# A change to a kernel

A Trainium2 kernel in Tile. Each change is traced through the code before it is run; then its result is given, and at the end why.

## The inputs

From the reference program:

~~~python
D_MODEL = 1024
BATCH = 1
SEQ = 512
DEPTH = 1
CHUNK = 64
D_MIX = D_MODEL
ATTN_HEADS = 8
ATTN_KV_HEADS = 2
HEAD_DIM = 64
ATTN_GROUP = ATTN_HEADS // ATTN_KV_HEADS
WINDOW = 128
WIN_CHUNKS = WINDOW // CHUNK
BAND = (WIN_CHUNKS + 1) * CHUNK
D_ATTN = ATTN_HEADS * HEAD_DIM
D_KV = ATTN_KV_HEADS * HEAD_DIM
POOL_WINDOWS = (2, 4, 8, 16)
POOL_GROUPS = len(POOL_WINDOWS)
D_POOL = D_MIX - D_ATTN
POOL_GROUP_DIM = D_POOL // POOL_GROUPS
D_IN = D_ATTN + 2 * D_KV + D_POOL
REL_BUCKETS = 32
REL_MAX_DIST = 128
PEER_KEYS = 128
PEER_EXPERTS = PEER_KEYS * PEER_KEYS
PEER_HEADS = 8
PEER_TOPK = 16
PEER_QDIM = 256
PEER_HALF = PEER_QDIM // 2
PEER_TOKEN_BLOCK = 128
EPS = 1e-6
NEG_INF = -1e30
DEPTH_2 = 2
GRID_W = 64
CTX_LEN = 256
N_MIXERS = 4
NORM_EPS = 1e-6
ROPE_THETA = 10000.0
BLOCK = 128
NEG_INF_2 = -1e30
DIFF_HEADS = D_MODEL // (2 * HEAD_DIM)
DIFF_V_DIM = 2 * HEAD_DIM
DIFF_QK_WIDTH = 2 * DIFF_HEADS * HEAD_DIM
DIFF_V_WIDTH = DIFF_HEADS * DIFF_V_DIM
def setup_inputs(seed=0):
    out = dict(first_inputs(seed))
    for name, value in second_inputs(seed + 1).items():
        if name != "x":
            out[name + "_2"] = value
    return out
def setup_inputs(seed=0):
    import zlib
    import numpy as np
    out = dict(_drawn_inputs(seed))
    spreads = {}
    factors = {'norm1_g': 4.196,
     'q_norm_g': 8.0,
     'k_norm_g': 8.0,
     'attn_sinks': 8.0,
     'pool_scale': 4.859,
     'norm2_g': 49.881,
     'norm2_2': 10.149,
     'diff_q_norm_2': 8.0,
     'diff_k_norm_2': 8.0,
     'diff_lam_q1_2': 64.0,
     'diff_lam_k1_2': 64.0,
     'diff_lam_q2_2': 200.0,
     'diff_lam_k2_2': 8.0,
     'diff_subln_2': 40.296,
     'rel_bias': 3.129,
     'sc_w_in_2': 3.597,
     'sc_conv_w_2': 3.606,
     'sc_w_out_2': 3.606}
    for name, (base, spread) in spreads.items():
        noise = np.random.default_rng([zlib.crc32(name.encode()), seed]).standard_normal(out[name].shape)
        drawn = base * np.exp(spread * noise) if base else spread * noise
        out[name] = jnp.asarray(drawn.astype(out[name].dtype))
    for name, factor in factors.items():
        out[name] = (out[name] * factor).astype(out[name].dtype)
    return out
~~~

## The kernel

This version passes the check below. Parts that the changes do not touch are left out, as marked.

~~~python
import math
from contextlib import ExitStack, contextmanager
from functools import partial
import numpy as np
import concourse.bass as bass
import concourse.tile as tile
from concourse import mybir
from concourse._compat import with_exitstack
from concourse.masks import make_identity
F32 = mybir.dt.float32
F32R = mybir.dt.float32r
F16 = mybir.dt.float16
U32 = mybir.dt.uint32
I32 = mybir.dt.int32
AF = mybir.ActivationFunctionType
ALU = mybir.AluOpType
AX = mybir.AxisListType
PSUM = bass.MemoryType.PSUM
DRAM = bass.MemoryType.DRAM
P = 128
D = 1024
KT = 8
T = 512
NT = 4
CTX = 256
EPS = 1e-6
NEG = -1e30
LAM_INIT = 0.8 - 0.6 * math.exp(-0.3 * 0)
SQRT_MAX = 1.8446742e19
FF = 2816
FKT = FF // P
TB = 16
NG = 64
HALVES = ((0, 256), (256, T))
ND = T - NG
NB = ND // TB
NACT = 10
NSP = 32
NPRE = 10
NPH = 8
PMB = 4
CROWS = [(0, 1, 16), (1, 2, 8), (2, 3, 5), (3, 4, 4), (4, 5, 3), (5, 8, 2), (8, 16, 1)]
COFF = [0, 16, 24, 29, 33, 36, 38, 40] + list(range(42, 50))
NCAND = 50
GS = 16384.0
VEC = {}
def _vec_layout():
    at = 0
    for name, n in (
        ("norm1_g", 8), ("norm2_g", 8), ("n1_0", 8), ("n1_1", 8), ("n2_0", 8), ("n2_1", 8),
        ("ada_b", 96), ("pool_scale", 4), ("qn", 1), ("kn", 1), ("dqn", 1), ("dkn", 1),
        ("subln", 1), ("conv", 24),
    ):
        VEC[name] = (at, n)
        at += n
    return at
NVEC = _vec_layout()
@with_exitstack
def decoder_kernel(ctx: ExitStack, tc: tile.TileContext, I, out):
    nc = tc.nc
    V, A, G, PE = nc.vector, nc.scalar, nc.gpsimd, nc.tensor
    const = ctx.enter_context(tc.tile_pool(name="const", bufs=1))
    res = ctx.enter_context(tc.tile_pool(name="res", bufs=1))
    wp = ctx.enter_context(tc.tile_pool(name="wp", bufs=4))
    scr = ctx.enter_context(tc.tile_pool(name="scr", bufs=4))
    sm = ctx.enter_context(tc.tile_pool(name="sm", bufs=4))
    mmp = ctx.enter_context(tc.tile_pool(name="mmp", bufs=2, space=PSUM))
    aux = [None, 0]
    drp = ctx.enter_context(tc.tile_pool(name="drp", bufs=1, space=DRAM))
    ident = const.tile([P, P], F32, name="ident")
    make_identity(nc, ident)
    ones = const.tile([P, P], F32, name="ones")
    V.memset(ones, 1.0)
    ident16 = const.tile([P, P], F16, name="ident16")
    V.tensor_copy(ident16, ident)
    mhalf = const.tile([P, 8], F32, name="mhalf")
    V.memset(mhalf, -0.5)
    vec = const.tile([P, NVEC], F32, name="vec")
    nc.sync.dma_start(vec, I["vec"])
    sel = const.tile([P, 8, 16], F32, name="sel")
    nc.gpsimd.dma_start(sel, I["sel"])
    def vc(name, j=0):
        return vec[:, VEC[name][0] + j:VEC[name][0] + j + 1]
    x = res.tile([P, KT, T], F32, name="x")
    for j in range(KT):
        nc.sync.dma_start(x[:, j], I["x"][:, j])
    hi = res.tile([P, KT, T], F32R, name="hi")
    lo = res.tile([P, KT, T], F32R, name="lo")
    acc = res.tile([P, T], F32, name="acc")
    turn = [0]
    def mm_tile(name="mm"):
        turn[0] += 1
        if aux[0] is not None and turn[0] % (aux[1] // 2 + 1):
            return aux[0].tile([P, T], F32, tag="ax", name=name)
        return mmp.tile([P, T], F32, tag="mm", name=name)
    ax_tile = mm_tile
    @contextmanager
    def aux_pool(name, bufs=6):
        with tc.tile_pool(name=name, bufs=bufs, space=PSUM) as p:
            aux[:] = p, bufs
            yield
            aux[0] = None
    def load_w(src, n=8, pool_lo=False):
        raw = wp.tile([P, 8, P], F32, tag="raw", name="raw", bufs=3)
        wh = wp.tile([P, 8, P], F32R, tag="wh", name="wh")
        wl = wp.tile([P, 8, P], F32R, tag="wl", name="wl")
        nc.sync.dma_start(raw[:, :n], src)
        A.activation(wh[:, :n], raw[:, :n], AF.Copy)
        (G if pool_lo else V).tensor_tensor(wl[:, :n], raw[:, :n], wh[:, :n].bitcast(F32), ALU.subtract)
        return wh, wl
    def mm3(ps, w, xh, xl, n=8, n0=0, start=True, stop=True):
        wh, wl = w
        for i in range(n):
            s = start and i == 0
            PE.matmul(ps, wh[:, i], xh(i), start=s, stop=False)
            PE.matmul(ps, wh[:, i], xl(i), start=False, stop=False)
            PE.matmul(ps, wl[:, i], xh(i), start=False, stop=stop and i == n - 1)
    def part3(ps, w, xh, xl, i, c0, c1, first, last):
        wh, wl = w
        PE.matmul(ps, wh[:, i], xh(i)[:, c0:c1], start=first, stop=False)
        PE.matmul(ps, wh[:, i], xl(i)[:, c0:c1], start=False, stop=False)
        PE.matmul(ps, wl[:, i], xh(i)[:, c0:c1], start=False, stop=last)
    def linear(srcs, evac, xh=None, xl=None, N=T, n=8, pool_lo=False, head=None, tail=None, between=None):
        xh = xh or (lambda i: hi[:, i])
        xl = xl or (lambda i: lo[:, i])
        order = list(range(n))
        j0, j1 = 0, len(srcs)
        if head:
            j0 = 4
            ws = [load_w(src, n, pool_lo) for src in srcs[:4]]
            for c0, c1 in head:
                pss = [mm_tile()[:, :c1 - c0] for _ in ws]
                for i in order:
                    for w, ps in zip(ws, pss):
                        part3(ps, w, xh, xl, i, c0, c1, i == order[0], i == order[-1])
                    if between:
                        between()
                for j, ps in enumerate(pss):
                    evac(j, ps, c0, c1)
        if tail:
            j1 -= 4
        for j in range(j0, j1):
            w = load_w(srcs[j], n, pool_lo)
            ps = mm_tile()[:, :N]
            for i in order:
                part3(ps, w, xh, xl, i, 0, N, i == order[0], i == order[-1])
            evac(j, ps, 0, N)
        if tail:
            ranges, then = tail
            ws = [load_w(src, n, pool_lo) for src in srcs[j1:]]
            for c0, c1 in ranges:
                for j, w in enumerate(ws):
                    ps = mm_tile()[:, :c1 - c0]
                    for i in order:
                        part3(ps, w, xh, xl, i, c0, c1, i == order[0], i == order[-1])
                    evac(j1 + j, ps, c0, c1)
                then(c0, c1)
    def split(h, l, src, scale=None):
        if scale is None:
            A.activation(h, src, AF.Copy)
            V.tensor_tensor(l, src, h.bitcast(F32), ALU.subtract)
        else:
            A.activation(h, src, AF.Copy, scale=scale)
            V.scalar_tensor_tensor(l, src, scale, h.bitcast(F32), ALU.mult, ALU.subtract)
    def ss_add(xt, j, c0, c1, a):
        if j == 0:
            A.activation(a[:, c0:c1], xt[:, j, c0:c1], AF.Square)
        else:
            sq = scr.tile([P, T], F32, tag="s2k", name="sq")
            A.activation(sq[:, :c1 - c0], xt[:, j, c0:c1], AF.Square)
            V.tensor_tensor(a[:, c0:c1], a[:, c0:c1], sq[:, :c1 - c0], ALU.add)
    def rpow(dst, src_ap, n, scale, shape=None):
        t = sm.tile([P, 8], F32, tag="rp", name="rp")
        tv = t[:, :n] if shape is None else t[:, :n].rearrange("p (a b) -> p a b", a=shape[0])
        V.tensor_scalar(tv, src_ap, scale, EPS, ALU.mult, ALU.add)
        G.tensor_tensor(dst, t[:, :n], mhalf[:, :n], ALU.pow)
    def head_rstd(dst, rows, nt):
        rw = scr.tile([P, T], F32, tag="s2k", name="rw")
# ... lines 179 to 184 left out
        m = sm.tile([P, 64], F32, tag="hm", name="hm", bufs=2)
        y = sm.tile([P, 64], F32, tag="hy", name="hy", bufs=2)
# ... lines 187 to 192 left out
    def head_rows(dst, r, nt):
        pt = ax_tile("pt")
        for t in range(nt):
            PE.transpose(pt[:16, t * P:(t + 1) * P], r[:, t], ident)
        A.activation(dst[:16, :nt * P], pt[:16, :nt * P], AF.Copy)
    def add_sq(rows, src, j, first, last, c0=0, c1=T):
        sq = scr.tile([P, T], F32, tag="s2k", name="sq")
        A.activation(sq[:, :c1 - c0], src, AF.Square)
        PE.matmul(rows[:16, c0:c1], sel[:, j], sq[:, :c1 - c0], start=first, stop=last)
    def rstd_bc(a, c0, c1):
        n, nt = c1 - c0, (c1 - c0) // P
        ps = mm_tile("ssp")
        for t in range(nt):
            PE.matmul(ps[:, t * P:(t + 1) * P], a[:, c0 + t * P:c0 + (t + 1) * P], ones, start=True, stop=True)
        r = sm.tile([P, 4], F32, tag="r4", name="r4")
        rpow(r[:, :nt], ps[:, :n].rearrange("p (t n) -> p t n", n=P)[:, :, 0], nt, 1.0 / D)
        pb = mm_tile("rbc")
        for t in range(nt):
            PE.matmul(pb[:, t * P:(t + 1) * P], r[:, t:t + 1].to_broadcast([P, P]), ident, start=True, stop=True)
        return pb[:, :n]
    def norm_apply(xt, c0, c1, a, acol, shcol, oh, ol):
        pb = rstd_bc(a, c0, c1)
        for k in range(KT):
            a0 = scr.tile([P, T], F32, tag="s2k", name="a0")[:, :c1 - c0]
            h, l = oh[:, k, c0:c1], ol[:, k, c0:c1]
            V.scalar_tensor_tensor(a0, xt[:, k, c0:c1], acol(k), pb, ALU.mult, ALU.mult)
            if shcol is None:
                split(h, l, a0)
            else:
                A.activation(h, a0, AF.Identity, bias=shcol(k))
                V.scalar_tensor_tensor(l, a0, shcol(k), h.bitcast(F32), ALU.add, ALU.subtract)
    def normer(acol, shcol=None):
        return lambda c0, c1: norm_apply(x, c0, c1, acc, acol, shcol, hi, lo)
    def add_res(gcol=None, ss=True):
        def ev(j, ps, c0, c1):
            if gcol is None:
                V.tensor_tensor(x[:, j, c0:c1], x[:, j, c0:c1], ps, ALU.add)
            else:
                V.scalar_tensor_tensor(x[:, j, c0:c1], ps, gcol(j), x[:, j, c0:c1], ALU.mult, ALU.add)
            if ss:
                ss_add(x, j, c0, c1, acc)
        return ev
# ... lines 235 to 237 left out
    mod = res.tile([P, 2, 48], F32, name="mod")
    cmod = res.tile([P, 16], F32, name="cmod")
    acols = res.tile([P, 5, 8], F32, name="acols")
    with tc.tile_pool(name="mix", bufs=1) as mx:
        bias = mx.tile([P, 8, 256], F32, name="bias")
        nc.gpsimd.dma_start(bias, I["bias"])
        sink = mx.tile([P, 8], F32, name="sink")
        nc.gpsimd.dma_start(sink, I["sinks"].to_broadcast([P, 8]))
        rcnt = mx.tile([P, 4, 16], F32, name="rcnt")
        nc.gpsimd.dma_start(rcnt, I["rcnt"])
        poolw = mx.tile([P, 4, P], F32, name="poolw")
        nc.gpsimd.dma_start(poolw, I["pool_w"])
        q1 = mx.tile([P, 4, T], F32, name="q1")
        k1 = mx.tile([P, T], F32, name="k1")
        vT = mx.tile([P, T], F32, name="vT")
        pch = mx.tile([P, 4, T], F32, name="pch")
        vpad = mx.tile([P, NT, 2, P], F32, name="vpad")
        ah = mx.tile([P, 4, T], F32R, name="ah")
        al = mx.tile([P, 4, T], F32R, name="al")
# ... lines 257 to 259 left out
        rb = mx.tile([P, T], F32, name="rb")
# ... lines 261 to 278 left out
        selT = mx.tile([16, P], F32, name="selT")
        nc.gpsimd.dma_start(selT, I["selT"][:, 4])
        rqk = mx.tile([P, NT, 16], F32, name="rqk")
        head_rstd(rqk, rows1, NT)
        rq8 = mx.tile([P, NT, 8], F32, name="rq8")
        V.tensor_scalar(rq8, rqk[:, :, 0:8], 0.125, None, ALU.mult)
        gqk = mx.tile([P, 1], F32, name="gqk")
        V.tensor_tensor(gqk, vc("qn"), vc("kn"), ALU.mult)
        krow = mx.tile([16, T], F32, name="krow")
        head_rows(krow, rqk, NT)
        kb = ax_tile("kb")
        PE.matmul(kb, selT, krow, start=True, stop=True)
        V.scalar_tensor_tensor(k1, k1, gqk, kb, ALU.mult, ALU.mult)
        auxs.__exit__(None, None, None)
        s2c = tc.tile_pool(name="s2a", bufs=2, space=PSUM)
# ... lines 294 to 296 left out
        for t in range(NT):
            k0 = max(t - 1, 0) * P
            nk = (t + 1) * P - k0
            sb = mx.tile([P, 8, 256], F32, tag="sb", name="sb", bufs=2)
            for ip in range(2):
                ps = s2p.tile([P, 2, 2, 256], F32, tag="s2", name="s")
                for i2 in range(2):
                    for hf in range(2):
                        pr = slice(hf * 64, hf * 64 + 64)
                        PE.matmul(ps[:, hf, i2, :nk], q1[pr, 2 * ip + i2, t * P:(t + 1) * P], k1[pr, k0:k0 + nk],
                                  start=True, stop=True)
                for i2 in range(2):
                    for hf in range(2):
# ... lines 310 to 312 left out
            m = sm.tile([P, 8], F32, tag="m8", name="m8")
            V.tensor_reduce(m, sb[:, :, :nk], AX.X, ALU.max)
            V.tensor_tensor(m, m, sink, ALU.max)
            es = sm.tile([P, 8], F32, tag="es", name="es")
            V.tensor_tensor(es, sink, m, ALU.subtract)
            V.tensor_scalar(m, m, -1.0, None, ALU.mult)
            den = sm.tile([P, 8], F32, tag="den", name="den")
# ... lines 320 to 328 left out
            for s, (hf, kj) in enumerate(steps):
# ... lines 330 to 332 left out
                pT = scr.tile([P, T], F32, tag="s2k", name="pT")
                if s % 2:
                    V.tensor_copy(pT, pt)
                else:
                    A.activation(pT, pt, AF.Copy)
                PE.matmul(po, vpad[:, k0 // P + kj, hf], pT, start=s == 0, stop=s == len(steps) - 1)
            pov = po.rearrange("p (i n) -> p i n", n=P)
            split(ah[:, :, t * P:(t + 1) * P], al[:, :, t * P:(t + 1) * P], pov)
        auxs.__exit__(None, None, None)
        s2c.__exit__(None, None, None)
        auxs = aux_pool("ax3")
        auxs.__enter__()
        linear([I["w_in"][6 + j] for j in range(4)], lambda j, ps, c0, c1: ev_in(6 + j, ps))
        for g in range(4):
            cur = pch[:, g]
            for lv in range(g + 1):
                sh = 1 << lv
                nxt = mx.tile([P, T], F32, tag="pw", name="pw", bufs=2)
# ... lines 351 to 353 left out
            d = mx.tile([P, T], F32, tag="pd", name="pd", bufs=2)
            V.scalar_tensor_tensor(d, cur, 1.0 / (2 << g), pch[:, g], ALU.mult, ALU.subtract)
            V.tensor_tensor(d[:, :16], cur[:, :16], rcnt[:, g], ALU.mult)
            V.tensor_tensor(d[:, :16], d[:, :16], pch[:, g, :16], ALU.subtract)
            ps = mm_tile("pm")
            PE.matmul(ps, poolw[:, g], d, start=True, stop=True)
            split(hi[:, 4 + g], lo[:, 4 + g], ps, vc("pool_scale", g))
        linear([I["w_out"][j] for j in range(KT)], add_res(),
               lambda i: ah[:, i] if i < 4 else hi[:, i], lambda i: al[:, i] if i < 4 else lo[:, i],
               tail=(HALVES, normer(lambda k: vc("norm2_g", k))))
        auxs.__exit__(None, None, None)
    def col(t2, j):
        return t2[:, j:j + 1]
    gdr = drp.tile([NB, P, P, TB], F32, name="gdr")
    adr = drp.tile([NSP, P, ND], F32, name="adr") if NSP else None
    exc = tc.tile_pool(name="ex", bufs=1)
    ex = exc.__enter__()
    if NG:
        h2n = ex.tile([P, D], F32, name="h2n")
        idx = ex.tile([P, NG], I32, name="idx")
        gwt = ex.tile([P, NG], F32, name="gwt")
        dot = ex.tile([P, NG], F32, name="dot")
        gacc = ex.tile([P, D], F32, name="gacc")
        gjk = ex.tile([P, D], F16, name="gjk")
        fold = ex.tile([P, NG], F32, name="fold")
        nc.gpsimd.dma_start(fold, I["fold"])
    xhd = lambda i: hi[:, i, :ND]
    xld = lambda i: lo[:, i, :ND]
    def expert_up(c0, c1, pool_lo=False, spill=False):
        acts = []
        def ev_u(c, ps, *_):
            at = ex.tile([P, ND], F32, tag="act", name="act", bufs=NACT)
            A.activation(at, ps, AF.Gelu)
            if spill:
                nc.scalar.dma_start(adr[c0 + c], at)
            acts.append(at)
        linear([I["peer_u"][c] for c in range(c0, c1)], ev_u, xhd, xld, ND, pool_lo=pool_lo)
        return acts
    rtc = tc.tile_pool(name="rt", bufs=1)
    rt = rtc.__enter__()
    e1T = rt.tile([P, T], F16, name="e1T")
    e2T = rt.tile([P, T], F16, name="e2T")
    ghi = rt.tile([P, T], F16, name="ghi")
    glo = rt.tile([P, T], F16, name="glo")
    with aux_pool("axr"):
        if NG:
            for q in range(2):
                pn = ax_tile("pn")
                for u in range(4):
                    k = 4 * q + u
                    tmp = scr.tile([P, T], F32, tag="s2k", name="tmp")
                    tm = tmp[:, :P].rearrange("p (r t) -> p r t", t=NG)
                    V.tensor_tensor(tm, hi[:, k, ND:].bitcast(F32).unsqueeze(1).to_broadcast([P, P // NG, NG]),
                                    lo[:, k, ND:].bitcast(F32).unsqueeze(1).to_broadcast([P, P // NG, NG]), ALU.add)
                    PE.transpose(pn[:, u * P:(u + 1) * P], tmp[:, :P], ident)
                A.activation(h2n[:, q * T:(q + 1) * T], pn, AF.Copy)
        with tc.tile_pool(name="rs", bufs=1) as rs:
            skT = rs.tile([P, 16, P], F32, name="skT")
            nc.gpsimd.dma_start(skT, I["subkeys"])
            tv = rs.tile([P, NT, 16, 16], F32, name="tv")
            tiu = rs.tile([P, NT, 16, 16], U32, name="tiu")
            def top16(vals, pos, src, w):
                rep = rs.tile([P, P], F32, tag="rep", name="rep", bufs=3)
                V.max(vals[:, 0:8], src)
                V.max_index(pos[:, 0:8], vals[:, 0:8], src)
                V.match_replace(rep[:, :w], vals[:, 0:8], src, -3.0e38)
                V.max(vals[:, 8:16], rep[:, :w])
                V.max_index(pos[:, 8:16], vals[:, 8:16], rep[:, :w])
            def ev_q(j, ps, c0, c1):
                n = c1 - c0
                qt = rs.tile([P, T], F32, tag="qt", name="qt", bufs=2)
                A.activation(qt[:, :n], ps, AF.Copy)
                pss = mm_tile("pss")
                for t in range(n // P):
                    PE.matmul(pss[:, t * P:(t + 1) * P], qt[:, t * P:(t + 1) * P], skT[:, j], start=True, stop=True)
                sc = rs.tile([P, T], F32, tag="sc", name="sc", bufs=3)
                A.activation(sc[:, :n], pss[:, :n], AF.Copy)
                for t in range(n // P):
                    top16(tv[:, c0 // P + t, j], tiu[:, c0 // P + t, j], sc[:, t * P:(t + 1) * P], P)
# ... lines 433 to 436 left out
            cand = rs.tile([P, NT * 8, NCAND], F32, name="cand")
# ... lines 438 to 444 left out
            best = rs.tile([P, NT, 8, 16], F32, name="best")
            pos = rs.tile([P, NT, 8, 16], U32, name="pos")
# ... lines 447 to 449 left out
            bmax = rs.tile([P, NT, 8, 1], F32, name="bmax")
# ... lines 451 to 453 left out
            gsum = rs.tile([P, NT, 8], F32, name="gsum")
            V.tensor_reduce(gsum, best, AX.X, ALU.add)
            V.reciprocal(gsum, gsum)
            gts = rs.tile([P, NT, 16, 8], F32, name="gts")
            V.tensor_tensor(gts.rearrange("p t k h -> p t h k"), best,
                            gsum.unsqueeze(3).to_broadcast([P, NT, 8, 16]), ALU.mult)
            SH = [P, NT, 16, 8]
            pc = rs.tile(SH, F16, name="pc")
            V.tensor_copy(pc.rearrange("p t k h -> p t h k"), pos)
            li = rs.tile([P, 2, 16, NT, 8], F16, name="li")
            for s in range(2):
                V.tensor_copy(li[:, s], tiu.rearrange("p t (h s) k -> p s k t h", s=2)[:, s])
            dl = rs.tile([P, 15, NT, 8], F16, name="dl")
            V.tensor_tensor(dl, li[:, 0, 1:16], li[:, 0, 0:15], ALU.subtract)
            def over_k(ap):
                return ap.unsqueeze(2).to_broadcast(SH)
            e1 = rs.tile(SH, F16, name="e1")
            e2 = rs.tile(SH, F16, name="e2")
            V.tensor_copy(e1, over_k(li[:, 0, 0]))
            for a in range(1, 16):
                msk = rs.tile(SH, F16, tag="msk", name="msk", bufs=2)
                prd = rs.tile(SH, F16, tag="prd", name="prd", bufs=2)
# ... lines 476 to 479 left out
                if a == 1:
                    V.tensor_tensor(e2, pc, msk, ALU.subtract)
                else:
                    V.tensor_tensor(e2, e2, msk, ALU.subtract)
            bb = rs.tile(SH, F16, name="bb")
            V.tensor_copy(bb, e2)
            for b in range(16):
                msk = rs.tile(SH, F16, tag="msk", name="msk", bufs=2)
# ... lines 488 to 490 left out
                else:
                    prd = rs.tile(SH, F16, tag="prd", name="prd", bufs=2)
                    V.tensor_tensor(prd, msk, over_k(li[:, 1, b]), ALU.mult)
                    V.tensor_tensor(e2, e2, prd, ALU.add)
            if NG:
                idf = rs.tile([P, P], F32, name="idf")
                V.scalar_tensor_tensor(idf, e1[:, NT - 1].rearrange("p k h -> p (k h)"), float(P),
                                       e2[:, NT - 1].rearrange("p k h -> p (k h)"), ALU.mult, ALU.add)
                idi = rs.tile([P, P], I32, name="idi")
                V.tensor_copy(idi, idf)
                gl = gts[:, NT - 1].rearrange("p k h -> p (k h)")
                if NG == P:
                    V.tensor_copy(idx, idi)
                    V.tensor_copy(gwt, gl)
                else:
                    V.tensor_copy(idx[64:128], idi[64:128, 64:128])
                    V.tensor_copy(gwt[64:128], gl[64:128, 64:128])
                    nc.gpsimd.dma_start(idx[0:64], idi[64:128, 0:64])
                    nc.gpsimd.dma_start(gwt[0:64], gl[64:128, 0:64])
            for t in range(-(-ND // P)):
                ts = slice(t * P, (t + 1) * P)
                p16 = mmp.tile([P, 2, P], F16, tag="mm", name="p16")
# ... lines 513 to 518 left out
                gsc = rs.tile([P, P], F32, tag="gsc", name="gsc", bufs=2)
# ... lines 520 to 522 left out
        with tc.tile_pool(name="gb", bufs=2) as gb:
            iot = gb.tile([P, P, TB], F16, name="iot", bufs=1)
            G.iota(iot, [[1, P], [0, TB]], base=0, channel_multiplier=0, allow_small_or_imprecise_dtypes=True)
            for b in range(NB):
                bs = slice(b * TB, (b + 1) * TB)
                def bc(tl):
                    return tl[:, bs].unsqueeze(1).to_broadcast([P, P, TB])
                oa = gb.tile([P, P, TB], F16, tag="oa", name="oa")
                ob = gb.tile([P, P, TB], F16, tag="ob", name="ob", bufs=1)
                oh = gb.tile([P, P, TB], F16, tag="oh", name="oh")
                ol = gb.tile([P, P, TB], F16, tag="ol", name="ol")
# ... lines 534 to 537 left out
                gst = gb.tile([P, P, TB], F32, tag="gst", name="gst")
                for t0 in range(0, TB, 4):
                    ps = ax_tile("gps").rearrange("p (u n) -> p u n", u=4)
                    for u in range(4):
                        PE.matmul(ps[:, u], oa[:, :, t0 + u], oh[:, :, t0 + u], start=True, stop=False)
                        PE.matmul(ps[:, u], oa[:, :, t0 + u], ol[:, :, t0 + u], start=False, stop=True)
                    A.activation(gst[:, :, t0:t0 + 4].rearrange("p i t -> p t i"), ps, AF.Copy, scale=1.0 / GS)
                nc.scalar.dma_start(gdr[b], gst)
                if b % 2:
                    expert_up(NPRE + b // 2, NPRE + b // 2 + 1, True, True)
    rtc.__exit__(None, None, None)
    auxs = aux_pool("axe")
    auxs.__enter__()
    expert_up(NPRE + NB // 2, NSP, True, True)
    with tc.tile_pool(name="ev", bufs=1) as ev_:
        cs = ev_.tile([P, 2, D], F32, name="cs")
        nc.gpsimd.dma_start(cs[:, 0], I["c"].to_broadcast([P, D]))
        nc.gpsimd.dma_start(cs[:, 1], I["c_ctx"].to_broadcast([P, D]))
        A.activation(cs, cs, AF.Silu)
        gate = [None]
        def dve_gated(inst):
            if gate[0] is not None:
                tc.add_manual_dep(inst.ins, gate[0].ins.name, mybir.DependencyInfo(
                    mybir.DependencyClass.NoSync, mybir.DependencyReason.DATA), reason="pace")
        def modulation(n):
            l, j = divmod(n, 48)
            aw = ev_.tile([P, D], F32, tag="gu", name="aw", bufs=3)
            nc.gpsimd.dma_start(aw, I["ada_w"][l, j])
            dve_gated(V.tensor_tensor_reduce(gjk, aw, cs[:, 0], 1.0, 0.0, ALU.mult, ALU.add, mod[:, l, j:j + 1]))
            if l == 0 and j < 16:
                V.tensor_tensor_reduce(gjk, aw, cs[:, 1], 1.0, 0.0, ALU.mult, ALU.add, cmod[:, j:j + 1])
        def mods_done():
            ab = vec[:, VEC["ada_b"][0]:VEC["ada_b"][0] + 96].rearrange("p (l n) -> p l n", l=2)
            V.tensor_tensor(mod, mod, ab, ALU.add)
            V.tensor_tensor(cmod, cmod, ab[:, 0, 0:16], ALU.add)
            for n, (m, g) in enumerate(((mod[:, 0, 8:16], "n1_0"), (mod[:, 0, 32:40], "n2_0"),
                                        (mod[:, 1, 8:16], "n1_1"), (mod[:, 1, 32:40], "n2_1"),
                                        (cmod[:, 8:16], "n1_0"))):
                V.scalar_tensor_tensor(acols[:, n], m, 1.0, vec[:, VEC[g][0]:VEC[g][0] + 8], ALU.add, ALU.mult)
        def ev_last(j, ps, c0, c1):
            e1_ = T if c1 == ND else c1
            V.tensor_tensor(x[:, j, c0:c1], x[:, j, c0:c1], ps, ALU.add)
            ss_add(x, j, c0, e1_, acc)
        def norm_l0(c0, c1):
            normer(lambda k: col(acols[:, 0], k), lambda k: col(mod[:, 0], k))(c0, T if c1 == ND else c1)
        def gather(up, s):
            gu = ev_.tile([P, D], F32, tag="gu", name="gu", bufs=3)
            nc.gpsimd.indirect_dma_start(
                out=gu, out_offset=None, in_=I["peer_ur" if up else "peer_vr"],
                in_offset=bass.IndirectOffsetOnAxis(ap=idx[:, s:s + 1], axis=0))
            if up:
                dve_gated(V.tensor_tensor_reduce(gjk, gu, h2n, 1.0, 0.0, ALU.mult, ALU.add, dot[:, s:s + 1]))
            elif s == 0:
                dve_gated(V.tensor_scalar(gacc, gu, dot[:, s:s + 1], None, ALU.mult))
            else:
                dve_gated(V.scalar_tensor_tensor(gacc, gu, dot[:, s:s + 1], gacc, ALU.mult, ALU.add))
        def gates_on():
            A.activation(dot, dot, AF.Gelu)
            V.tensor_tensor(dot, dot, gwt, ALU.mult)
        work = []
        ups, dns, mds = ([partial(gather, True, s) for s in range(NG)], [partial(gather, False, s) for s in range(NG)],
                         [partial(modulation, n) for n in range(96)])
        g0 = NSP // 8
        side = [[] for _ in range(16)]
        for g in range(g0):
            side[g], mds = mds[:8], mds[8:]
        half = len(mds) // 2
        for part, m in ((ups, mds[:half]), (dns, mds[half:])):
            k = max(len(part), len(m))
            for i in range(k):
                work += part[i * len(part) // k:(i + 1) * len(part) // k] + m[i * len(m) // k:(i + 1) * len(m) // k]
            if part is ups:
                work.append(gates_on)
        for i, fn in enumerate(work):
            side[g0 + i * (15 - g0) // len(work)].append(fn)
        for g in range(16):
            gt = ev_.tile([P, NB, 8, TB], F32, tag="gt", name="gt", bufs=1)
            nc.gpsimd.dma_start(
                gt.rearrange("p b i t -> p b (i t)"),
                gdr[:, :, g * 8:(g + 1) * 8, :].rearrange("b p i t -> p b (i t)"))
            if g * 8 >= NSP:
                acts = expert_up(8 * g, 8 * g + 8)
            phs, pls = [], []
            for c in range(8):
                if g * 8 < NSP:
                    at = ex.tile([P, ND], F32, tag="act", name="act", bufs=NACT)
                    nc.sync.dma_start(at, adr[g * 8 + c])
                else:
                    at = acts[c]
                V.tensor_tensor(at.rearrange("p (b t) -> p b t", t=TB), at.rearrange("p (b t) -> p b t", t=TB),
                                gt[:, :, c], ALU.mult)
                ph = ev_.tile([P, ND], F32R, tag="ph", name="ph", bufs=NPH)
                pl = ev_.tile([P, ND], F32R, tag="pl", name="pl", bufs=NPH)
                A.activation(ph, at, AF.Copy)
                gate[0] = V.tensor_tensor(pl, at, ph.bitcast(F32), ALU.subtract)
                phs.append(ph[:, :ND])
                pls.append(pl[:, :ND])
            for fn in side[g]:
                fn()
            if g == 14:
                mods_done()
            if NG and g == 15:
                for j in range(KT):
                    pf = mm_tile("pf")
                    PE.matmul(pf[:, :NG], gacc[:, j * P:(j + 1) * P], fold, start=True, stop=True)
                    V.tensor_tensor(x[:, j, ND:], x[:, j, ND:], pf[:, :NG], ALU.add)
            linear([I["peer_v"][g, j] for j in range(8)], add_res(ss=False) if g < 15 else ev_last,
                   lambda i: phs[i], lambda i: pls[i], ND,
                   tail=None if g < 15 else (((0, 256), (256, ND)), norm_l0))
    auxs.__exit__(None, None, None)
    exc.__exit__(None, None, None)
    with tc.tile_pool(name="da", bufs=1) as da:
        q2 = da.tile([P, 8, T], F32, name="q2")
        k2 = da.tile([P, 8, T + CTX], F32, name="k2")
        vn = da.tile([P, 8, 6, P], F32, name="vn")
        rq = da.tile([P, NT, 16], F32, name="rq")
        nlam = da.tile([P, 1], F32, name="nlam")
        lc = da.tile([P, 4], F32, name="lc")
        with tc.tile_pool(name="dp", bufs=1) as dp:
            lam4 = dp.tile([P, 4, 64], F32, name="lam4")
            nc.gpsimd.dma_start(lam4, I["lam"].to_broadcast([P, 4, 64]))
            lj = dp.tile([P, 64], F32, name="lj")
            le = dp.tile([P, 2], F32, name="le")
# ... lines 661 to 675 left out
            cosT = dp.tile([P, T], F32, name="cosT")
            sinT = dp.tile([P, T], F32, name="sinT")
            rotm = dp.tile([P, P], F32, name="rotm")
            nc.gpsimd.dma_start(cosT, I["cosT"])
            nc.gpsimd.dma_start(sinT, I["sinT"])
            nc.gpsimd.dma_start(rotm, I["rotm"])
            xc = vn.rearrange("p a b c -> p (a b c)")[:, :KT * CTX].rearrange("p (k t) -> p k t", k=KT)
            nc.gpsimd.dma_start(xc, I["ctx"])
            ch = dp.tile([P, KT, CTX], F32R, name="ch")
            cl = dp.tile([P, KT, CTX], F32R, name="cl")
            selT = dp.tile([16, 8, P], F32, name="selT")
            nc.gpsimd.dma_start(selT, I["selT"])
            cacc = dp.tile([P, CTX], F32, name="cacc")
            for j in range(KT):
                ss_add(xc, j, 0, CTX, cacc)
            norm_apply(xc, 0, CTX, cacc, lambda k: col(acols[:, 4], k), lambda k: col(cmod, k), ch, cl)
            def rope(dst, xg, c0=0, c1=T):
                n = c1 - c0
                pr = mm_tile("pr")[:, :n]
                PE.matmul(pr, rotm, xg, start=True, stop=True)
                V.tensor_tensor(dst, xg, cosT[:, c0:c1], ALU.mult)
                t2 = scr.tile([P, T], F32, tag="s2k", name="t2")[:, :n]
                V.tensor_tensor(t2, pr, sinT[:, c0:c1], ALU.mult)
                V.tensor_tensor(dst, dst, t2, ALU.add)
            with aux_pool("ax2"):
                rows = ax_tile("rows")
                def ev_q2(j, ps, c0, c1):
                    add_sq(rows, ps, j, j == 0 and c0 == 0, j == 7, c0, c1)
                    xg = scr.tile([P, T], F32, tag="s2k", name="xg")[:, :c1 - c0]
                    A.activation(xg, ps, AF.Copy, scale=vc("dqn"))
                    rope(q2[:, j, c0:c1], xg, c0, c1)
# ... lines 707 to 709 left out
                krow = dp.tile([16, T + CTX], F32, name="krow")
# ... lines 711 to 713 left out
                for j in range(8):
# ... lines 715 to 720 left out
                    xg = scr.tile([P, T], F32, tag="s2k", name="xg")
# ... lines 722 to 728 left out
                rk = dp.tile([P, 6, 16], F32, name="rk")
# ... lines 730 to 733 left out
                for j in range(8):
# ... lines 735 to 739 left out
                    vt = dp.tile([P, T + CTX], F32, tag="vt", name="vt", bufs=1)
# ... lines 741 to 750 left out
                    for c0, c1 in ((0, T), (T, T + CTX)):
                        pb = ax_tile("pb")
                        PE.matmul(pb[:, :c1 - c0], selT[:, j], krow[:, c0:c1], start=True, stop=True)
                        V.tensor_tensor(k2[:, j, c0:c1], k2[:, j, c0:c1], pb[:, :c1 - c0], ALU.mult)
        NK = T + CTX
        with tc.tile_pool(name="at", bufs=4) as at:
            pend = []
            def later():
                if pend:
                    pend.pop(0)()
            def attn_out(h, aT, th):
                W = 2 * P
                ts = slice(th * W, th * W + W)
                st = {}
                def pv(c0, c1):
                    if c0 == 0:
                        st["po"] = mm_tile("po")
                    for c in range(c0, c1):
                        PE.matmul(st["po"][:, :W], vn[:, h, c], aT[:, c], start=c == 0, stop=c == 5)
                    if c1 == 6:
                        st["oT"] = scr.tile([P, T], F32, tag="s2k", name="oT")
                        A.activation(st["oT"][:, :W], st["po"][:, :W], AF.Copy)
                def norm():
# ... lines 774 to 776 left out
                    sq = scr.tile([P, T], F32, tag="s2k", name="sq")[:, :W]
                    A.activation(sq, pn, AF.Square)
                    ss = sm.tile([P, 2], F32, tag="ss", name="ss")
                    V.tensor_reduce(ss, sq.rearrange("p (t n) -> p t n", n=P), AX.X, ALU.add)
                    msk = sm.tile([P, 2], F32, tag="msk", name="msk")
                    V.tensor_scalar(msk, ss, lc[:, 3:4], 1.0 - LAM_INIT, ALU.is_lt, ALU.mult)
                    r2 = sm.tile([P, 2], F32, tag="r2", name="r2")
# ... lines 784 to 786 left out
                    st["on"] = scr.tile([P, T], F32, tag="s2k", name="on")
                    V.tensor_tensor(st["on"][:, :W].rearrange("p (t n) -> p t n", n=P),
                                    pn.rearrange("p (t n) -> p t n", n=P),
                                    r2.unsqueeze(2).to_broadcast([P, 2, P]), ALU.mult)
                def fin():
                    pq = mm_tile("pq")[:, :W]
                    for t in range(2):
                        PE.transpose(pq[:, t * P:(t + 1) * P], st["on"][:, t * P:(t + 1) * P], ident)
                    split(hi[:, h, ts], lo[:, h, ts], pq, vc("subln"))
                return [partial(pv, 0, 6), norm, fin]
            def scores(h2, t, m, ccs, pms):
                ts = slice(t * P, (t + 1) * P)
                qi = 4 * m + h2
                sps = [s2p.tile([P, 1024], F32, tag="s2", name="sp") for _ in range(2)]
                for c0, c1 in ((0, 512), (512, 768)):
                    for e in range(2):
                        pr = slice(e * 64, e * 64 + 64)
                        PE.matmul(sps[e][:, c0:c1], q2[pr, qi, ts], k2[pr, qi, c0:c1], start=True, stop=True)
                for e in range(2):
                    sp, cc = sps[e], ccs[e]
                    mx_ = sm.tile([P, 1], F32, tag="mx", name="mx")
                    V.tensor_reduce(mx_, sp[:, :NK], AX.X, ALU.min)
                    pm = at.tile([P, NK], F32, tag="pm", name="pm", bufs=PMB)
                    A.activation(pm, sp[:, :NK], AF.Exp, bias=mx_, scale=-1.0, accum_out=cc[:, m:m + 1])
                    pms[e].append(pm)
            def combine(cc, p0, p1_):
                V.reciprocal(cc, cc)
                V.tensor_tensor(cc, cc, lc[:, 0:2], ALU.mult)
                A.activation(p0, p0, AF.Copy, scale=cc[:, 0:1])
                V.scalar_tensor_tensor(p0, p1_, cc[:, 1:2], p0, ALU.mult, ALU.add)
            def turn_over(p0, aT, t):
                ts = slice((t % 2) * P, (t % 2 + 1) * P)
                p1 = mm_tile("p1")
                for c in range(4):
                    PE.transpose(p1[:, c * P:(c + 1) * P], p0[:, c * P:(c + 1) * P], ident)
                p2 = mm_tile("p2")
                for c in range(2):
                    PE.transpose(p2[:, c * P:(c + 1) * P], p0[:, (4 + c) * P:(5 + c) * P], ident)
                A.activation(aT[:, 0:4, ts], p1.rearrange("p (c n) -> p c n", n=P), AF.Copy)
                V.tensor_copy(aT[:, 4:6, ts], p2[:, :CTX].rearrange("p (c n) -> p c n", n=P))
            with tc.tile_pool(name="s2b", bufs=3, space=PSUM) as s2p:
                prev = None
                for u in range(17):
                    cur = None
                    if u < 16:
                        h2, t = divmod(u, 4)
                        if t % 2 == 0:
                            aTs = [at.tile([P, 6, 2 * P], F32, tag="aT", name="aT") for _ in range(2)]
                        cur = (h2, t, [sm.tile([P, 2], F32, tag="cc", name="cc") for _ in range(2)], ([], []), aTs)
                    for m in range(2):
# ... lines 837 to 842 left out
                        later()
                        if prev and prev[1] % 2:
                            pend += attn_out(2 * prev[0] + m, prev[4][m], prev[1] // 2)
                        if u >= 16 or len(pend) > 4:
                            later()
                    prev = cur
            with aux_pool("ax4"):
                linear([I["w_o2"][j] for j in range(8)], add_res(lambda j: col(mod[:, 0], 16 + j)),
                       head=[(0, T)], between=later,
                       tail=(HALVES, normer(lambda k: col(acols[:, 1], k), lambda k: col(mod[:, 0], 24 + k))))
    def ffn(l):
        with tc.tile_pool(name=f"ff{l}", bufs=2) as fp, aux_pool(f"axf{l}"):
            xh, xl = (lambda i: hi[:, i]), (lambda i: lo[:, i])
            k0 = 0
            for gn in (8, 7, 7):
                hid = [[fp.tile([P, T], F32R, tag=n, name=n, bufs=12) for _ in range(gn)] for n in ("ph", "pl")]
                def ev_h(jj, ps, c0, c1, pg=[None]):
                    c, up = divmod(jj, 2)
                    if not up:
                        pg[0] = ps
                        return
                    sg = scr.tile([P, T], F32, tag="s2k", name="sg")[:, :c1 - c0]
                    A.activation(sg, pg[0], AF.Silu)
                    V.tensor_tensor(sg, sg, ps, ALU.mult)
                    split(hid[0][c][:, c0:c1], hid[1][c][:, c0:c1], sg)
                linear([I["w_gu"][l, s * FKT + c] for c in range(k0, k0 + gn) for s in range(2)], ev_h,
                       head=HALVES if k0 == 0 else None)
                last = k0 + gn == FKT
                res_ = add_res(lambda j: col(mod[:, l], 40 + j), ss=last and l == 0)
                def ev_add(j, ps, c0, c1):
                    res_(j, ps, c0, c1)
                    if last and l == 1:
                        nc.sync.dma_start(out[:, j, c0:c1], x[:, j, c0:c1])
                linear([I["w_dn"][l, j, :, k0:k0 + gn] for j in range(8)], ev_add,
                       lambda i: hid[0][i], lambda i: hid[1][i], n=gn,
                       tail=(HALVES, normer(lambda k: col(acols[:, 2], k), lambda k: col(mod[:, 1], k)))
                       if last and l == 0 else None)
                k0 += gn
    ffn(0)
    with tc.tile_pool(name="sc1", bufs=1) as sp1, aux_pool("ax5"):
        ch = sp1.tile([P, KT, T], F32R, name="ch")
        cl = sp1.tile([P, KT, T], F32R, name="cl")
        cgu, gates = {}, {}
        def ev_c(n, ps, c0, c1):
            j, s = divmod(n, 3)
            if s == 0:
                if c0 == 0:
                    cgu[j] = [sp1.tile([P, T], F32, tag=n_, name=n_, bufs=2) for n_ in ("cg", "cu")]
                A.activation(cgu[j][0][:, c0:c1], ps, AF.Copy)
            elif s == 1:
                V.tensor_tensor(cgu[j][1][:, c0:c1], cgu[j][0][:, c0:c1], ps, ALU.mult)
            else:
                gates.setdefault(j, []).append((c0, c1, ps))
                if c1 < T:
                    return
                cv, cu = cgu[j]
                V.tensor_scalar(cv, cu, vc("conv", 8 + j), None, ALU.mult)
                V.scalar_tensor_tensor(cv[:, 1:], cu[:, :T - 1], vc("conv", j), cv[:, 1:], ALU.mult, ALU.add)
                V.scalar_tensor_tensor(cv[:, :T - 1], cu[:, 1:], vc("conv", 16 + j), cv[:, :T - 1], ALU.mult, ALU.add)
                for a, b, pb in gates[j]:
                    V.tensor_tensor(cv[:, a:b], cv[:, a:b], pb, ALU.mult)
                split(ch[:, j], cl[:, j], cv)
        linear([I["sc_in"][s * 8 + j] for j in range(8) for s in (1, 2, 0)], ev_c, head=HALVES)
        linear([I["sc_out"][j] for j in range(8)], add_res(lambda j: col(mod[:, 1], 16 + j)),
               lambda i: ch[:, i], lambda i: cl[:, i],
               tail=(HALVES, normer(lambda k: col(acols[:, 3], k), lambda k: col(mod[:, 1], 24 + k))))
    ffn(1)
def _lay(w):
    k, n = w.shape
    return np.ascontiguousarray(w.reshape(k // P, P, n // P, P).transpose(2, 1, 0, 3))
def _cols(v):
    return v.reshape(-1, P).T
def _bucket(rel):
    nb, me = 16, 8
    n = np.abs(rel)
    nf = np.maximum(n, 1).astype(np.float32)
    large = me + (np.log(nf / np.float32(me)) / np.float32(math.log(128 / me)) * np.float32(nb - me)).astype(np.int32)
    large = np.minimum(large, nb - 1)
    return np.where(rel > 0, nb, 0) + np.where(n < me, n, large)
def _arrays(i):
    f = np.float32
# ... lines 924 to 952 left out
    a["c_ctx"] = i["c_ctx_2"].reshape(1, D)
    a["ada_w"] = i["ada_w_2"].transpose(0, 2, 1).reshape(2, 48, P, D)
    a["lam"] = np.stack([i["diff_lam_q1_2"][0], i["diff_lam_k1_2"][0], i["diff_lam_q2_2"][0], i["diff_lam_k2_2"][0]])[None]
    qkv = i["diff_w_qkv_2"][0]
# ... lines 957 to 975 left out
    parts = {
# ... lines 977 to 980 left out
        "qn": np.tile(i["q_norm_g"][0], 2)[:, None], "kn": np.tile(i["k_norm_g"][0], 2)[:, None],
        "dqn": np.tile(i["diff_q_norm_2"][0], 2)[:, None], "dkn": np.tile(i["diff_k_norm_2"][0], 2)[:, None],
# ... lines 983 to 986 left out
def kernel(**inputs):
# ... lines 988 to 991 left out
    aps = {
        k: nc.dram_tensor(f"in_{k}", v.shape, mybir.dt.from_np(v.dtype), kind="ExternalInput").ap()
        for k, v in arrays.items()
    }
    out = nc.dram_tensor("out_y", (P, KT, T), F32, kind="ExternalOutput").ap()
# ... lines 997 to 1002 left out
~~~

## The check

Each version is built for the chip and then run in the instruction-level simulator with its race detector on. The run must end, and the outputs must be finite and agree with the reference within bounds. A version can fail by a data race, a semaphore race, a deadlock, NaN or inf, wrong values, a read of memory that it has not written, or a refusal by the build. The simulator fills memory that was never written with NaN and refuses most reads of bytes that still belong to an earlier tile. Tile gives a tile its slot at its first write; tiles of one tag take their slots in the order in which the code first writes them, while other ready work may be reordered; a deadlock over slots is found when the kernel is built. The race detector takes semaphore waits and drains, with what follows from them, as order. Queue order serves between TensorE's matmuls and transposes, except in the row-tile case below; on another engine it does not order a compute instruction's write after an earlier compute instruction's read, whatever the distance. It also counts as data races, when nothing orders them, two engines on one PSUM bank and 32-partition quadrant, reads included; two matmuls from different row tiles of one tiling mode into one bank and quadrant; and two Pool instructions in which different Q7 cores both read or both write the same 16 partitions, the cores being counted from each operand's start partition. A wait on an engine's compute instruction covers its earlier compute instructions. Most reads of SBUF or PSUM bytes last written under another tensor's name are refused, padding included.

## Change 1, to the kernel above

~~~diff
--- before.py
+++ after.py
@@ -38,7 +38,7 @@
 NSP = 32
 NPRE = 10
 NPH = 8
-PMB = 4
+PMB = 7
 CROWS = [(0, 1, 16), (1, 2, 8), (2, 3, 5), (3, 4, 4), (4, 5, 3), (5, 8, 2), (8, 16, 1)]
 COFF = [0, 16, 24, 29, 33, 36, 38, 40] + list(range(42, 50))
 NCAND = 50
~~~

### Trace

1. The diff has one hunk: `PMB = 4` becomes `PMB = 7`. The only printed use is `pm = at.tile([P, NK], F32, tag="pm", name="pm", bufs=PMB)`. It touches the slot count of tag `pm` in pool `at`, in SBUF. No printed shape, index, PSUM bank or explicit semaphore uses the constant.

2. Reuse of the slots. For each unit u, m runs over 0 and 1, and e over 0 and 1 inside `scores`, so four `pm` tiles are made per unit, 64 over u = 0..15. The call sites of `scores`, `combine` and `turn_over` lie in the partly omitted lines 837 to 842. With four slots, unit 1 reuses slots 0..3. With seven, unit 0 takes 0..3, and unit 1 takes 4, 5, 6 and then a slot that unit 0 has released. Can an odd slot count break the order? Each reuse is tracked per tile through its accessors, and the tag only gains slots, from 4 to 7. A deadlock that four slots avoid is not created by more slots of the same tag.

3. Operands. `A.activation(pm, sp[:, :NK], AF.Exp, ...)` writes all 768 columns of a `pm` tile, and `combine` and `turn_over` read `p0` within those columns: transposes c = 0..5 read up to column 767. No unwritten bytes appear because of more slots. ScalarE reading PSUM and writing SBUF is legal, and unchanged.

4. Space. One `pm` tile is 768 × 4 = 3072 bytes per partition. The tag goes from 12288 to 21504 bytes, a growth of 9216. Does that fit while `at` is open? The pools alive there are const, res, wp, scr, sm, da and at. `mix`, `ex`, `rt`, `ev` and `dp` are closed; the `at` block stands after the `dp` block, at its indentation.

5. const: ident 512, ones 512, ident16 256, mhalf 32, sel 8·16·4 = 512. For vec, NVEC = 48 + 96 + 4 + 4 + 1 + 24 = 177, so 708 bytes. Sum 2532.

6. res: x, hi and lo are 8·512·4 = 16384 each, 49152 together; acc 2048; mod 384; cmod 64; acols 160. Sum 51808.

7. wp: raw 3 × 4096 = 12288, wh 4 × 4096 = 16384, wl 16384. Sum 45056. scr: tag `s2k`, 4 × 2048 = 8192.

8. sm, printed tags without padding: rp 128, hm 512, hy 512, r4 64, m8 128, es 128, den 128, ss 32, msk 32, r2 32, mx 16, cc 32. Sum 1744. Omitted lines can only add tags.

9. da: q2 8·512·4 = 16384; k2 8·768·4 = 24576; vn 8·6·128·4 = 24576; rq 256; nlam 4; lc 16. Sum 65812.

10. at: `aT` is [P, 6, 256] F32, 6144 bytes, with the pool default `bufs=4`: 24576. Adding `pm` at seven slots, 21504, gives 46080.

11. Total after the change: 2532 + 51808 = 54340; + 45056 = 99396; + 8192 = 107588; + 1744 = 109332; + 65812 = 175144; + 46080 = 221224 bytes per partition. The Trainium skill's SBUF size table gives 224 KiB active on trn2 less 16 KiB of DMA-descriptor scratch, about 208 KiB usable, or about 212,800 bytes. The sum exceeds it by about 8,400 bytes, before any padding or hidden tag.

12. Is the limit consistent with the version that passes? With four slots the same sum is 221224 − 9216 = 212008, which is about 800 bytes under that. So the earlier version fits with almost nothing to spare. Even a fifth buffer, 3072 bytes, would not fit.

13. Could any counted pool be gone by then? hi, lo, x and mod are used by `fin` and the `w_o2` linear; wp is used by that linear inside the same `with` of `at`; scr and sm serve `pv` and `norm`. The pools const, res, wp, scr and sm are entered on `ctx` and close only at the kernel's end. q2, k2 and vn belong to `da`, which encloses `at`. Nothing can be taken off.

14. PSUM in that span is `mmp` with 2 banks and `s2b` with 3 × 4096 bytes, 6 banks: eight in all, and unaffected.

15. Weighing: rotation, operands and PSUM are sound; the space for pool `at` is short by at least about 8,400 bytes on every schedule. The forecast is that the build refuses the kernel for lack of SBUF space, before anything is simulated.

Verdict before the run: the build refuses it (chance of passing: 5 in 100).

### Result

The version was refused by the build.

~~~text
ValueError: Not enough space for pool "at" with 45 kb per partition, max_allocated=0 in MemoryType.SB. There was 36.1875 kb per partition left
  Pool allocated at kernel.py:756
  line 998, in kernel: decoder_kernel(tc, aps, out)
~~~

## Trying a fix

Step 11 found this fault. The message's 45 kb is step 10's 46080 bytes, and its 36.1875 kb is 37056, so 9024 are missing. Giving up one `aT` slot (6144) and one `raw` slot (4096) frees 10240 and keeps `PMB = 7`.

~~~diff
--- before.py
+++ after.py
@@ -102,5 +102,5 @@
             aux[0] = None
     def load_w(src, n=8, pool_lo=False):
-        raw = wp.tile([P, 8, P], F32, tag="raw", name="raw", bufs=3)
+        raw = wp.tile([P, 8, P], F32, tag="raw", name="raw", bufs=2)
         wh = wp.tile([P, 8, P], F32R, tag="wh", name="wh")
         wl = wp.tile([P, 8, P], F32R, tag="wl", name="wl")
@@ -832,5 +832,5 @@
                         h2, t = divmod(u, 4)
                         if t % 2 == 0:
-                            aTs = [at.tile([P, 6, 2 * P], F32, tag="aT", name="aT") for _ in range(2)]
+                            aTs = [at.tile([P, 6, 2 * P], F32, tag="aT", name="aT", bufs=3) for _ in range(2)]
                         cur = (h2, t, [sm.tile([P, 2], F32, tag="cc", name="cc") for _ in range(2)], ([], []), aTs)
                     for m in range(2):
~~~

Pool `at` needs 18432 + 21504 = 39936 bytes against 37056 + 4096 = 41152, leaving 1216. `raw` is read right after its load, so two slots cannot deadlock. For `aT`, `turn_over` likely serves `prev` before `later()`; recounting `pend` then leaves at most one older tile unread when a new pair is written, so three slots suffice. The left-out call order is the remaining risk. Chance of passing: 88 in 100.

The patched version passed the check.

The run confirms that the freed bytes suffice and that no slot deadlock or race arises in the check; the patched version was not run on a chip. It cures the fault and keeps `PMB = 7`. It gives up room for overlap: one weight load ahead in every `load_w`, and one `aT` tile. The order of `turn_over` and `later()` was a guess at left-out lines, which the pass does not prove. Neither cut alone reaches 9024 bytes.

## Why change 1 failed

The rule that decides the case is space: a pool's request is the sum over its tags of slot bytes times slots, and it must fit in what the open pools around it leave per partition. The build applies it before anything runs. Before the change, `PMB = 4` kept the request of pool `at` at 12288 + 24576 = 36864 bytes, which fits in 37056 with 192 to spare.

On a chip. The build refuses this version, so no program exists and nothing reaches a chip.

The trace in hindsight. The forecast was right. Step 10 decided it, with the bytes that `at` asks for; step 11 set the total against about 208 KiB. The shortfall of about 8,400 in step 11 and the about 800 spare bytes in step 12 belong to a sum without padding or unseen tags, and step 11 says so. The message gives 9024 and 192. The roughly 600 bytes between are likely small tiles rounded up. Step 12's fifth slot, 3072 bytes, indeed exceeds 192. Steps 2 and 3 lean on unprinted call sites of `scores` and `combine`; the refusal came before they could be tested, and the patched version then passed with seven slots.

To carry over. When a buffer count is raised, multiply the slot's bytes by the new count and add every SBUF pool open around it, small-tile padding included. Where the old total already nears the usable limit, even one more slot may not fit.
